# Ordering the final-norm tail: gain-weighted rows, their scaling on two engines, and the output store

A Trainium2 kernel in raw Bass, reviewed for correctness before it was run.

## The reference

~~~python
import math
import jax, jax.numpy as jnp
from jax import lax
import numpy as np
D_MODEL = 1024
BATCH = 1
SEQ = 256
DEPTH = 2
CHUNK = 64
Q_BLOCK = 128
EPS = 1e-6
A_HEADS = 4
A_DK = 64
A_DV = 2 * A_DK
B_HEADS = 4
B_DH = 64
IDX_HEADS = 8
IDX_DIM = 32
DSA_TOPK_MAX = 256
C_HEADS = 4
C_Q_LORA = 256
C_KV_LORA = 128
C_NOPE = 32
C_ROPE = 16
C_DV = 64
ROPE_THETA = 10000.0
REL_BUCKETS = 32
REL_MAX_DIST = 128
N_GROUPS = 4
EXPERTS_PER_GROUP = 8
N_EXPERTS = N_GROUPS * EXPERTS_PER_GROUP
TOP_K_IN_GROUP = 2
D_EXPERT = 512
MOE_BLOCK = 256
IN_SPLITS = (A_HEADS * 2 * A_DK, A_HEADS * 2 * A_DK, A_HEADS * A_DV,
             B_HEADS * B_DH, B_HEADS * B_DH, B_HEADS * B_DH,
             IDX_HEADS * IDX_DIM, IDX_DIM, IDX_HEADS,
             C_Q_LORA, C_KV_LORA, C_ROPE)
D_IN = sum(IN_SPLITS)
D_MIX = A_HEADS * A_DV + B_HEADS * B_DH + C_HEADS * C_DV
kernel_name = "hymba_style_diff_dsa_mla_hiermoe"
def _rms_norm(x, g):
    xf = x.astype(jnp.float32)
    y = xf * lax.rsqrt(jnp.mean(xf * xf, axis=-1, keepdims=True) + EPS)
    return (y * g.astype(jnp.float32)).astype(x.dtype)
def _t5_bucket(rel):
    half = REL_BUCKETS // 2
    exact = half // 2
    ret = jnp.where(rel > 0, half, 0)
    n = jnp.abs(rel)
    nf = jnp.maximum(n, 1).astype(jnp.float32)
    large = exact + (jnp.log(nf / exact) / math.log(REL_MAX_DIST / exact) * (half - exact)).astype(jnp.int32)
    large = jnp.minimum(large, half - 1)
    return ret + jnp.where(n < exact, n, large)
def _chunk_mask(q0, n_keys):
    t = q0 + jnp.arange(Q_BLOCK)
    s = jnp.arange(n_keys)
    return (s[None, :] // CHUNK) <= (t[:, None] // CHUNK)
def _rel_bias(table, q0, n_keys):
    t = q0 + jnp.arange(Q_BLOCK)
    s = jnp.arange(n_keys)
    b = table[_t5_bucket(s[None, :] - t[:, None])]
    return jnp.transpose(b, (2, 0, 1)).astype(jnp.float32)
def _rope_tables(seq):
    pos = jnp.arange(seq, dtype=jnp.float32)
    inv = ROPE_THETA ** (-jnp.arange(0, C_ROPE, 2, dtype=jnp.float32) / C_ROPE)
    ang = pos[:, None] * inv[None, :]
    return jnp.cos(ang), jnp.sin(ang)
def _rope(x, cos, sin):
    xf = x.astype(jnp.float32)
    x1, x2 = jnp.split(xf, 2, axis=-1)
    return jnp.concatenate([x1 * cos - x2 * sin, x1 * sin + x2 * cos], axis=-1).astype(x.dtype)
def _diff_attention(q, k, v, lam, lam_init, sub_gain, table):
    seq = q.shape[1]
    outs = []
    for q0 in range(0, seq, Q_BLOCK):
        n_keys = q0 + Q_BLOCK
        logits = jnp.einsum('bqhmd,bkhmd->bhmqk', q[:, q0:n_keys], k[:, :n_keys],
                            preferred_element_type=jnp.float32) * (A_DK ** -0.5)
        logits = logits + _rel_bias(table, q0, n_keys)[None, :, None]
        logits = jnp.where(_chunk_mask(q0, n_keys), logits, -jnp.inf)
        p = jax.nn.softmax(logits, axis=-1)
        a = p[:, :, 0] - lam * p[:, :, 1]
        outs.append(jnp.einsum('bhqk,bkhd->bqhd', a.astype(v.dtype), v[:, :n_keys]))
    o = jnp.concatenate(outs, axis=1)
    return _rms_norm(o, sub_gain) * (1.0 - lam_init)
def _dsa_attention(q, k, v, q_idx, k_idx, w_idx, table):
    seq = q.shape[1]
    topk = min(DSA_TOPK_MAX, seq // 4)
    outs = []
    for q0 in range(0, seq, Q_BLOCK):
        q1 = q0 + Q_BLOCK
        n_idx = max(q1, topk)
        t = q0 + jnp.arange(Q_BLOCK)
        s = jnp.arange(n_idx)
        adm = (s[None, :] // CHUNK) <= (t[:, None] // CHUNK)
        dots = jnp.einsum('bqhd,bkd->bqhk', q_idx[:, q0:q1], k_idx[:, :n_idx],
                          preferred_element_type=jnp.float32) * (IDX_DIM ** -0.5)
        w = w_idx[:, q0:q1].astype(jnp.float32) * (IDX_HEADS ** -0.5)
        score = jnp.einsum('bqh,bqhk->bqk', w, jax.nn.relu(dots))
        score = jnp.where(adm[None], score, -jnp.inf)
        vals, sel = lax.top_k(score, topk)
        valid = jnp.isfinite(vals)
        k_sel = jax.vmap(lambda kk, ii: kk[ii])(k, sel)
        v_sel = jax.vmap(lambda vv, ii: vv[ii])(v, sel)
        bias = table[_t5_bucket(sel - t[None, :, None])].astype(jnp.float32)
        logits = jnp.einsum('bqhd,bqkhd->bqhk', q[:, q0:q1], k_sel,
                            preferred_element_type=jnp.float32) * (B_DH ** -0.5)
        logits = logits + jnp.swapaxes(bias, 2, 3)
        logits = jnp.where(valid[:, :, None, :], logits, -jnp.inf)
        p = jax.nn.softmax(logits, axis=-1)
        outs.append(jnp.einsum('bqhk,bqkhd->bqhd', p.astype(v.dtype), v_sel))
    return jnp.concatenate(outs, axis=1)
def _mla(c_q, c_kv, k_r, q_gain, kv_gain, w_uq, w_ukv, cos, sin):
    bsz, seq, _ = c_q.shape
    q = (_rms_norm(c_q, q_gain) @ w_uq).reshape(bsz, seq, C_HEADS, C_NOPE + C_ROPE)
    q_nope = q[..., :C_NOPE]
    q_rope = _rope(q[..., C_NOPE:], cos[:, None], sin[:, None])
    kv = (_rms_norm(c_kv, kv_gain) @ w_ukv).reshape(bsz, seq, C_HEADS, C_NOPE + C_DV)
    k_nope, v = kv[..., :C_NOPE], kv[..., C_NOPE:]
    k_rope = _rope(k_r, cos, sin)
    scale = (C_NOPE + C_ROPE) ** -0.5
    outs = []
    for q0 in range(0, seq, Q_BLOCK):
        n_keys = q0 + Q_BLOCK
        logits = (jnp.einsum('bqhd,bkhd->bhqk', q_nope[:, q0:n_keys], k_nope[:, :n_keys],
                             preferred_element_type=jnp.float32)
                  + jnp.einsum('bqhr,bkr->bhqk', q_rope[:, q0:n_keys], k_rope[:, :n_keys],
                               preferred_element_type=jnp.float32)) * scale
        logits = jnp.where(_chunk_mask(q0, n_keys), logits, -jnp.inf)
        p = jax.nn.softmax(logits, axis=-1)
        outs.append(jnp.einsum('bhqk,bkhd->bqhd', p.astype(v.dtype), v[:, :n_keys]))
    return jnp.concatenate(outs, axis=1)
def _hier_moe(x, w_group, b_group, w_expert, b_expert, w_gate, w_up, w_down):
    bsz, seq, d = x.shape
    n = bsz * seq
    xf = x.reshape(n, d)
    xr = xf.astype(jnp.float32)
    g_prob = jax.nn.softmax(xr @ w_group.astype(jnp.float32) + b_group.astype(jnp.float32), axis=-1)
    g_p, g_sel = lax.top_k(g_prob, 1)
    e_logits = (xr @ w_expert.astype(jnp.float32) + b_expert.astype(jnp.float32))
    e_logits = e_logits.reshape(n, N_GROUPS, EXPERTS_PER_GROUP)
    e_logits = jnp.take_along_axis(e_logits, g_sel[:, :, None], axis=1)[:, 0]
    e_p, e_sel = lax.top_k(jax.nn.softmax(e_logits, axis=-1), TOP_K_IN_GROUP)
    gate = g_p * e_p / jnp.sum(e_p, axis=-1, keepdims=True)
    expert = g_sel * EXPERTS_PER_GROUP + e_sel
    n_assign = n * TOP_K_IN_GROUP
    flat_e = expert.reshape(-1)
    flat_tok = jnp.repeat(jnp.arange(n), TOP_K_IN_GROUP)
    flat_gate = gate.reshape(-1)
    order = jnp.argsort(flat_e)
    se, stok, sgate = flat_e[order], flat_tok[order], flat_gate[order]
    counts = jnp.bincount(flat_e, length=N_EXPERTS)
    padded = (counts + MOE_BLOCK - 1) // MOE_BLOCK * MOE_BLOCK
    pad_end = jnp.cumsum(padded)
    pad_start = pad_end - padded
    raw_start = jnp.cumsum(counts) - counts
    dest = pad_start[se] + (jnp.arange(n_assign) - raw_start[se])
    n_rows = (n_assign + MOE_BLOCK - 1) // MOE_BLOCK * MOE_BLOCK + N_EXPERTS * MOE_BLOCK
    n_blocks = n_rows // MOE_BLOCK
    buf = jnp.zeros((n_rows, d), x.dtype).at[dest].set(xf[stok])
    blk_e = jnp.minimum(jnp.searchsorted(pad_end, jnp.arange(n_blocks) * MOE_BLOCK, side='right'),
                        N_EXPERTS - 1)
    def expert_block(args):
        xb, e = args
        h = jax.nn.silu(xb @ w_gate[e]) * (xb @ w_up[e])
        return h @ w_down[e]
    y = lax.map(expert_block, (buf.reshape(n_blocks, MOE_BLOCK, d), blk_e)).reshape(n_rows, d)
    y = y[dest] * sgate[:, None].astype(y.dtype)
    out = jax.ops.segment_sum(y, stok, num_segments=n)
    return out.reshape(bsz, seq, d)
def setup_inputs(seed: int = 0) -> dict:
    key = jax.random.key(seed)
    ks = jax.random.split(key, 24)
    f32 = jnp.float32
    def nrm(k, shape, scale):
        return jax.random.normal(k, shape, f32) * scale
    def gain(k, shape):
        return 1.0 + 0.02 * jax.random.normal(k, shape, f32)
    return {
        "x": nrm(ks[0], (BATCH, SEQ, D_MODEL), 1.0),
        "w_in": nrm(ks[1], (DEPTH, D_MODEL, D_IN), D_MODEL ** -0.5),
        "w_out": nrm(ks[2], (DEPTH, D_MIX, D_MODEL), D_MIX ** -0.5),
        "norm_mix": gain(ks[3], (DEPTH, D_MODEL)),
        "norm_ffn": gain(ks[4], (DEPTH, D_MODEL)),
        "rel_bias": nrm(ks[5], (REL_BUCKETS, A_HEADS + B_HEADS), 0.5),
        "lam_q1": nrm(ks[6], (DEPTH, A_DK), 0.1),
        "lam_k1": nrm(ks[7], (DEPTH, A_DK), 0.1),
        "lam_q2": nrm(ks[8], (DEPTH, A_DK), 0.1),
        "lam_k2": nrm(ks[9], (DEPTH, A_DK), 0.1),
        "diff_subln": gain(ks[10], (DEPTH, A_DV)),
        "mla_q_norm": gain(ks[11], (DEPTH, C_Q_LORA)),
        "mla_kv_norm": gain(ks[12], (DEPTH, C_KV_LORA)),
        "w_uq": nrm(ks[13], (DEPTH, C_Q_LORA, C_HEADS * (C_NOPE + C_ROPE)), C_Q_LORA ** -0.5),
        "w_ukv": nrm(ks[14], (DEPTH, C_KV_LORA, C_HEADS * (C_NOPE + C_DV)), C_KV_LORA ** -0.5),
        "w_group": nrm(ks[15], (DEPTH, D_MODEL, N_GROUPS), D_MODEL ** -0.5),
        "b_group": nrm(ks[16], (DEPTH, N_GROUPS), 0.01),
        "w_expert": nrm(ks[17], (DEPTH, D_MODEL, N_EXPERTS), D_MODEL ** -0.5),
        "b_expert": nrm(ks[18], (DEPTH, N_EXPERTS), 0.01),
        "w_gate": nrm(ks[19], (DEPTH, N_EXPERTS, D_MODEL, D_EXPERT), D_MODEL ** -0.5),
        "w_up": nrm(ks[20], (DEPTH, N_EXPERTS, D_MODEL, D_EXPERT), D_MODEL ** -0.5),
        "w_down": nrm(ks[21], (DEPTH, N_EXPERTS, D_EXPERT, D_MODEL), D_EXPERT ** -0.5),
        "norm_final": gain(ks[22], (D_MODEL,)),
    }
def reference(x, w_in, w_out, norm_mix, norm_ffn, rel_bias, lam_q1, lam_k1, lam_q2, lam_k2,
              diff_subln, mla_q_norm, mla_kv_norm, w_uq, w_ukv, w_group, b_group, w_expert,
              b_expert, w_gate, w_up, w_down, norm_final):
    bsz, seq, _ = x.shape
    cos, sin = _rope_tables(seq)
    split_at = np.cumsum(IN_SPLITS)[:-1].tolist()
    table_a = rel_bias[:, :A_HEADS]
    table_b = rel_bias[:, A_HEADS:]
    for l in range(DEPTH):
        h = _rms_norm(x, norm_mix[l])
        z = h @ w_in[l]
        (aq, ak, av, bq, bk, bv, iq, ik, iw, cq, ckv, ckr) = jnp.split(z, split_at, axis=-1)
        lam_init = 0.8 - 0.6 * math.exp(-0.3 * l)
        lam = (jnp.exp(jnp.sum(lam_q1[l].astype(jnp.float32) * lam_k1[l].astype(jnp.float32)))
               - jnp.exp(jnp.sum(lam_q2[l].astype(jnp.float32) * lam_k2[l].astype(jnp.float32)))
               + lam_init)
        ya = _diff_attention(aq.reshape(bsz, seq, A_HEADS, 2, A_DK),
                             ak.reshape(bsz, seq, A_HEADS, 2, A_DK),
                             av.reshape(bsz, seq, A_HEADS, A_DV),
                             lam, lam_init, diff_subln[l], table_a)
        yb = _dsa_attention(bq.reshape(bsz, seq, B_HEADS, B_DH),
                            bk.reshape(bsz, seq, B_HEADS, B_DH),
                            bv.reshape(bsz, seq, B_HEADS, B_DH),
                            iq.reshape(bsz, seq, IDX_HEADS, IDX_DIM), ik, iw, table_b)
        yc = _mla(cq, ckv, ckr, mla_q_norm[l], mla_kv_norm[l], w_uq[l], w_ukv[l], cos, sin)
        mix = jnp.concatenate([ya.reshape(bsz, seq, -1), yb.reshape(bsz, seq, -1),
                               yc.reshape(bsz, seq, -1)], axis=-1)
        x = x + mix @ w_out[l]
        x = x + _hier_moe(_rms_norm(x, norm_ffn[l]), w_group[l], b_group[l], w_expert[l],
                          b_expert[l], w_gate[l], w_up[l], w_down[l])
    return _rms_norm(x, norm_final)
_drawn_inputs = setup_inputs
def setup_inputs(seed=0):
    import zlib
    import numpy as np
    out = dict(_drawn_inputs(seed))
    spreads = {}
    factors = {'mla_q_norm': 4.51,
     'mla_kv_norm': 3.78,
     'b_group': 4.081,
     'b_expert': 3.679,
     'norm_final': 8.009,
     'lam_q2': 4.663}
    for name, (base, spread) in spreads.items():
        noise = np.random.default_rng([zlib.crc32(name.encode()), seed]).standard_normal(out[name].shape)
        drawn = base * np.exp(spread * noise) if base else spread * noise
        out[name] = __import__('jax').numpy.asarray(drawn.astype(out[name].dtype))
    for name, factor in factors.items():
        out[name] = (out[name] * factor).astype(out[name].dtype)
    return out
~~~

## The kernel before

This version failed with a data race:

~~~text
RaceCondition: Single-core race (core 0)
READ(rows) without proper synchronization with prior op WRITE(rows) which is DVE instruction #910, but this READ is only synchronized with DVE instructions through #907.
Prior Instruction I-3962 : DVE TensorTensor wait:S[ssq_ready]>=17 out=[dt.float32@rows_set+512:[[2048, 128], [1, 512]]] in=[dt.float32@pj_set+512:[[1024, 128], [1, 512]], dt.float32@lowrank_set+512:[[1152, 128], [1, 512]]] op=AluOpType.mult  update:S[own_dve]++1
Current Instruction I-1914 : ACT Activation wait:S[rms_ready]>=15 out=[dt.float32@rows_set+512:[[2048, 128], [1, 512]]] in=[dt.float32@rows_set+512:[[2048, 128], [1, 512]], 0, dt.float32@rms_set:[[16, 128], [1, 1]], 0] func=ActivationFunctionType.Copy  update:S[hn_ready]++1
~~~

Parts that the change does not touch are left out, as marked.

~~~python
import math
from contextlib import ExitStack
import numpy as np
import concourse.bass as bass
from concourse import mybir
ALU = mybir.AluOpType
ACT = mybir.ActivationFunctionType
AX = mybir.AxisListType
F32 = mybir.dt.float32
BF16 = mybir.dt.bfloat16
U32 = mybir.dt.uint32
I32 = mybir.dt.int32
P = 128
D_MODEL, SEQ, DEPTH, CHUNK = 1024, 256, 2, 64
EPS = 1e-6
A_HEADS, A_DK = 4, 64
A_DV = 2 * A_DK
B_HEADS, B_DH = 4, 64
IDX_HEADS, IDX_DIM = 8, 32
TOPK = min(256, SEQ // 4)
C_HEADS, C_Q_LORA, C_KV_LORA, C_NOPE, C_ROPE, C_DV = 4, 256, 128, 32, 16, 64
ROPE_THETA = 10000.0
REL_BUCKETS, REL_MAX_DIST = 32, 128
N_GROUPS, PER_GROUP, D_EXPERT = 4, 8, 512
N_EXPERTS = N_GROUPS * PER_GROUP
R_EXP = 8
R_COLS = R_EXP + N_EXPERTS
TOK = SEQ // P
KD = D_MODEL // P
KE = D_EXPERT // P
SLOTS = 8
SLOT = KD * 512
CAP = 32
QUAD = P // CAP
HALF = D_EXPERT // 2
BODY = 8
ROUNDS = N_EXPERTS // BODY
EXTRA = (8, 9)
MORE = SEQ // CAP - 1
MOST_OVER = (2 * SEQ - 1) // CAP
OVER = -(-MOST_OVER // 8) * 8
NEG = -1e30
TAKEN = -3e38
AQ, AK, AV, BQ, BK, BV, IQ, IK, IW, CQ, CKV, CKR = np.cumsum(
    [0, 512, 512, 512, 256, 256, 256, 256, 32, 8, 256, 128]).tolist()
D_IN = CKR + C_ROPE
WIN_CHUNKS = ((IK, D_IN), (BV, IK), (BQ, BV), (AQ, AK), (AK, AV), (AV, BQ))
R5 = D_IN - IW
C_ID, C_HALF, C_TRI, C_ONE, C_IOTA1, C_IOTA0 = 0, 128, 144, 272, 400, 432
C_COS, C_SIN, C_LAM, C_THR, C_CODE = 464, 496, 528, 532, 539
C_FIRST = C_TRI
C_ALL = C_CODE + N_EXPERTS * MORE + 1
LINE = SEQ + P
STEPS = ([("C", p, t) for t in range(2) for p in range(2)]
         + [("B", p, t) for t in range(2) for p in range(2)]
         + [("A", h, t) for t in range(2) for h in range(A_HEADS)])
NS = len(STEPS)
PJ_EV = 9 + 4 + 2
TR_EV = 2 + 8 + 2 + NS
RMS = 7
# ... lines 61 to 95 left out
FILLS = [1 + sum(place(n)[0] == s for n in range(3 * N_EXPERTS) if n not in EXTRA) for s in range(SLOTS)]
# ... lines 97 to 103 left out
REFILL = [n for n in range(3 * N_EXPERTS) if n not in EXTRA][SLOTS:SLOTS + 2]
# ... lines 105 to 123 left out
def trunk(nc, x_d, w_in, w_out, norm_mix, norm_ffn, rel_bias, lam_q1, lam_k1, lam_q2, lam_k2,
          diff_subln, mla_q_norm, mla_kv_norm, w_uq, w_ukv, w_group, b_group, w_expert, b_expert,
          w_gate, w_up, w_down, norm_final, consts_d, onehot_d, flip_d, out_d):
    lines_d = nc.dram_tensor("bias_lines", (8, LINE), F32, kind="Internal")
    ctx = ExitStack()
    with ctx:
        def sb(name, n, dt=F32):
            return ctx.enter_context(nc.sbuf_tensor(name, [P, n], dt))[:, :]
        def sem(name):
            return ctx.enter_context(nc.semaphore(name))
        def psum(name):
            return ctx.enter_context(nc.psum_tensor(name, [P, 2, 512], F32))[:, :, :]
        pj, lg, tr, pv = psum("pj"), psum("lg"), psum("tr"), psum("pv")
        acc = ((pj[:, 0], pj[:, 1]), (lg[:, 0], lg[:, 1]))
        wide_ps = tr.rearrange("p a b -> p (a b)")
        gu_ps = pv[:, 0, 0:HALF]
# ... lines 140 to 142 left out
        x = sb("x", TOK * D_MODEL).rearrange("p (t f) -> p t f", t=TOK)
        rows = sb("rows", TOK * D_MODEL).rearrange("p (t f) -> p t f", t=TOK)
        xT = sb("xT", KD * SEQ).rearrange("p (j s) -> p j s", j=KD)
        lam_in = sb("lam_in", 4 * A_DK).rearrange("p (v d) -> p v d", v=4)
# ... lines 147 to 153 left out
        wukv = lowrank[:, 768:]
        gain_end = lowrank[:, 0:D_MODEL]
        wr = sb("wr", KD * R_COLS).rearrange("p (j n) -> p j n", j=KD)
        br = sb("br", R_COLS)
# ... lines 158 to 190 left out
        qcT = av_flat[:, 0:512].rearrange("p (g s) -> p g s", g=2)
        kcT = av_flat[:, 512:1024].rearrange("p (g s) -> p g s", g=2)
        kpad = take(TOK * C_HEADS * 64).rearrange("p (t h d) -> p t h d", t=TOK, h=C_HEADS)
        vC = take(TOK * C_HEADS * C_DV).rearrange("p (t n) -> p t n", t=TOK)
        logit = take(1024).rearrange("p (b n) -> p b n", b=2)
        prob = take(1024).rearrange("p (b n) -> p b n", b=2)
        pT = take(1024).rearrange("p (b n) -> p b n", b=2)
        score = (take(P), take(2 * P))
        diag = logit[:, 0, 0:TOK * P].rearrange("p (t s) -> p t s", t=TOK)
        gain_ffn = zT_flat[:, 2048:2048 + D_MODEL]
        extra = arena[:, ARENA - SLOT:], arena[:, ARENA - 2 * SLOT:ARENA - SLOT]
        taken[0] = 0
        xg = xT.rearrange("p j s -> p (j s)").rearrange("p (b j s) -> p b j s", b=2, j=KD)
        h_rows = take(HALF)
        y = take(D_MODEL)
        pick = take(TOK * P).rearrange("p (t s) -> p t s", t=TOK)
        spent = extra[0][:, 0:TOK * D_MODEL]
        pgate = take(TOK * QUAD * P).rearrange("p (t e s) -> p t e s", t=TOK, e=QUAD)
        pgT = take(2 * TOK * P).rearrange("p (b t s) -> p b t s", b=2, t=TOK)
        hid = take(2 * P).rearrange("p (b c h s) -> p b c h s", b=2, c=HALF // P, h=2)
        e_neg = take(2 * P).rearrange("p (b c n) -> p b c n", b=2, c=HALF // P)
        sig = take(P).rearrange("p (c n) -> p c n", c=HALF // P)
        rlog = take(TOK * R_COLS).rearrange("p (t n) -> p t n", t=TOK)
        glog, elog = rlog[:, :, 0:R_EXP], rlog[:, :, R_EXP:]
        left = take(N_EXPERTS)
        top_g = take(TOK * 8).rearrange("p (t n) -> p t n", t=TOK)
        gneg = take(4)
        top = take(TOK * 8).rearrange("p (t n) -> p t n", t=TOK)
        topf = take(TOK * 8).rearrange("p (t n) -> p t n", t=TOK)
        ngmax, gsum, gexp, ge = take(4), take(4), take(16), take(8)
        chosen = take(TOK * N_EXPERTS).rearrange("p (t e) -> p t e", t=TOK)
        one0 = take(N_EXPERTS)
        cnt = take(N_EXPERTS)
        flags = take(N_EXPERTS * MORE)
        codes = take(OVER)
        shifted = take(2)
        assert taken[0] <= ARENA - len(EXTRA) * SLOT
        ident = con[:, C_ID:C_ID + P]
        xT_raw = rows.rearrange("p t f -> p (t f)").rearrange("p (j s) -> p j s", j=KD)
        x_steps = x.rearrange("q t (p j) -> q t j p", j=KD)
        rms_ps = lg[:, :, 0:P]
        onehot = ring[0:REL_BUCKETS, 7, 0:LINE]
        table = ring[0:REL_BUCKETS, 7, LINE:LINE + 8]
        lines = ring[0:8, 7, 512:512 + LINE]
        flip = ring[:, 7, 1024:1024 + P]
        slot_full = [sem(f"slot_full{s}") for s in range(SLOTS)]
        slot_free = [sem(f"slot_free{s}") for s in range(SLOTS)]
        extra_full, gain_f_in = [sem(f"extra_full{i}") for i in range(len(EXTRA))], sem("gain_f_in")
        first_half_used, refill_in = sem("first_half_used"), [sem(f"refill_in{i}") for i in range(len(REFILL))]
        gain_r_in, wr_ready, cnt_done = sem("gain_r_in"), sem("wr_ready"), sem("cnt_done")
        over_full = [sem(f"over_full{i}") for i in range(3)]
        over_free = sem("over_free")
        half_in, more_consts_in = sem("half_in"), sem("more_consts_in")
        consts_in, tables_in, flip_in, lines_out, bias_in = (
            sem("consts_in"), sem("tables_in"), sem("flip_in"), sem("lines_out"), sem("bias_in"))
        x_in = [sem(f"x_in{t}") for t in range(TOK)]
        xt_done, xt_read, diag_ready, rms_spread, xs_ready = (
            sem("xt_done"), sem("xt_read"), sem("diag_ready"), sem("rms_spread"), sem("xs_ready"))
        line_done, line_copied, bias_ready = sem("line_done"), sem("line_copied"), sem("bias_ready")
        flip_done, flip_read = sem("flip_done"), sem("flip_read")
        gain_in, small_in, final_in = sem("gain_in"), sem("small_in"), sem("final_in")
        router_in = sem("router_in")
        ssq_ready, rms_ready, pads_ready = sem("ssq_ready"), sem("rms_ready"), sem("pads_ready")
        hn_ready, cn_ready, lam_ready, lam_exped = (
            sem("hn_ready"), sem("cn_ready"), sem("lam_ready"), sem("lam_exped"))
        pj_done, pj_read, tr_done, tr_read = sem("pj_done"), sem("pj_read"), sem("tr_done"), sem("tr_read")
        lg_done, lg_read, pv_done, pv_read = sem("lg_done"), sem("lg_read"), sem("pv_done"), sem("pv_read")
        qk_ready, index_used, maxed, exped, mixed_p = (
            sem("qk_ready"), sem("index_used"), sem("maxed"), sem("exped"), sem("mixed_p"))
        mix_turned, mix_read = sem("mix_turned"), sem("mix_read")
        mix_ready, wo_done, x_added, x_summed = sem("mix_ready"), sem("wo_done"), sem("x_added"), sem("x_summed")
        xnT_done, xnT_read = sem("xnT_done"), sem("xnT_read")
        router_done, gmax_ready, gexped, emax_ready, eexped = (
            sem("router_done"), sem("gmax_ready"), sem("gexped"), sem("emax_ready"), sem("eexped"))
        chosen_ready, pos_done, over_ready = sem("chosen_ready"), sem("pos_done"), sem("over_ready")
        pick_ready, pgate_ready, pgt_read = sem("pick_ready"), sem("pgate_ready"), sem("pgt_read")
        wide_done, wide_read = sem("wide_done"), sem("wide_read")
        gu_done, gu_read, h_done, neg_exped, hid_ready = (
            sem("gu_done"), sem("gu_read"), sem("h_done"), sem("neg_exped"), sem("hid_ready"))
        acc_done = sem("acc_done")
        o_pick, o_pgt_read, o_wide, o_wide_read, o_gu, o_gu_read, o_h, o_neg, o_hid, o_comb = (
            sem(f"over_{n}") for n in ("pick", "pgt_read", "wide", "wide_read", "gu", "gu_read", "h",
                                       "neg", "hid", "comb"))
        own_dve, own_over, own_pool = sem("own_dve"), sem("own_over"), sem("own_pool")
        passed = {n: sem(f"passed_{n}") for n in ("sp", "act", "dve", "pe", "pool")}
        zero_ready, out_done = sem("zero_ready"), sem("out_done")
        x_tiled = x_d.rearrange("b (t p) f -> (b t) p f", p=P)
        out_tiled = out_d.rearrange("b (t p) f -> (b t) p f", p=P)
        win_v = w_in.rearrange("l (p j) n -> l p j n", j=KD)
        wout_v = w_out.rearrange("l (k p) n -> l p k n", k=KD)
        gate_v = w_gate.rearrange("l e (p j) d -> (l e) p j d", j=KD)
        up_v = w_up.rearrange("l e (p j) d -> (l e) p j d", j=KD)
        down_v = w_down.rearrange("l e (h p c) n -> (l e) p h c n", h=2, c=KE // 2)
        def chunk(s, n):
            return ring[:, s, 0:KD * n].rearrange("p (j n) -> p j n", j=KD)
        def down_chunk(flat):
            return flat.rearrange("p (k n) -> p k n", k=KE)
        def down_rows(flat):
            return flat.rearrange("p (h c n) -> p h c n", h=2, c=KE // 2)
        def nk(t):
            return P * (t + 1)
        def keys(t):
            return slice(SEQ - nk(t), SEQ)
        def load_small(eng, l):
            loads = (
                (gain_c[:, 0:C_Q_LORA], bcast_row(mla_q_norm, l, C_Q_LORA)),
                (gain_c[:, C_Q_LORA:], bcast_row(mla_kv_norm, l, C_KV_LORA)),
                (wuq, w_uq.rearrange("l (k p) n -> l p k n", k=2)[l]),
                (wukv, w_ukv[l]),
                (lam_in[:, 0, :], bcast_row(lam_q1, l, A_DK)),
                (lam_in[:, 1, :], bcast_row(lam_k1, l, A_DK)),
                (lam_in[:, 2, :], bcast_row(lam_q2, l, A_DK)),
                (lam_in[:, 3, :], bcast_row(lam_k2, l, A_DK)),
                (subln, diff_subln.rearrange("l (p o) -> l p o", o=1)[l]),
            )
            assert len(loads) == SMALL
            for dst, src in loads:
                eng.dma_start(dst, src).then_inc(small_in, 16)
        def load_router(eng, l):
            loads = (
                (wr[:, :, 0:N_GROUPS], w_group.rearrange("l (p j) n -> l p j n", j=KD)[l]),
                (wr[:, :, R_EXP:], w_expert.rearrange("l (p j) n -> l p j n", j=KD)[l]),
                (br[:, 0:N_GROUPS], bcast_row(b_group, l, N_GROUPS)),
# ... lines 314 to 320 left out
        def _(sp):
# ... lines 322 to 328 left out
            for l in range(DEPTH):
# ... lines 330 to 346 left out
                for m in range(ROUNDS):
                    for c in (*range(6), *EXTRA, 6, 7, *range(EXTRA[-1] + 1, 3 * BODY)) if m == 0 else range(3 * BODY):
                        e, part = chunks_of(m)[c]
                        e += l * N_EXPERTS + m * BODY
                        if m == 0 and c == 5:
                            sp.wait_ge(lg_done, at(l, NS, 8))
                            sp.dma_start(gain_ffn, bcast_row(norm_ffn, l, D_MODEL)).then_inc(gain_f_in, 16)
                            if l == DEPTH - 1:
                                sp.dma_start(gain_end, bass.AP(norm_final.tensor, norm_final.offset, [[0, P], [1, D_MODEL]])
                                             ).then_inc(final_in, 16)
                        if m == 0 and c in EXTRA:
# ... lines 358 to 409 left out
            for t in range(TOK):
                sp.wait_ge(hn_ready, 2 * t + 2)
                sp.dma_start(out_tiled[t], rows[:, t, :]).then_inc(out_done, 16)
            sp.wait_ge(out_done, 16 * TOK)
        @block.gpsimd
# ... lines 415 to 461 left out
        def _(act):
# ... lines 463 to 590 left out
                def neg_exp(b):
                    return nc.scalar.activation(e_neg[:, b], h_ps[:, :, 0:2, :].rearrange("p c h s -> p c (h s)"),
                                                ACT.Exp, scale=-1.0)
                for m in range(ROUNDS):
                    r = l * ROUNDS + m
                    def wide(n, *dst):
                        for half in range(2):
                            act.wait_ge(wide_done, at(r, WIDE, n + half))
                            copy(dst[half], tr[:, half]).then_inc(wide_read, 1)
                    def gathered(q):
                        wide(gather_use(q), *(xg[:, q, 4 * h:4 * h + 4, :].rearrange("p j s -> p (j s)")
                                              for h in range(2)))
                    def products_out(e):
                        act.wait_ge(gu_done, at(r, BODY, e + 1))
                        copy(h_rows, gu_ps).then_inc(gu_read, 1)
                    def exponent(e):
                        act.wait_ge(h_done, at(r, BODY, e + 1))
                        neg_exp(e % 2).then_inc(neg_exped, 1)
                    def y_out(e):
                        wide(y_use(e), y[:, 0:512], y[:, 512:])
                    gathered(0)
                    products_out(0)
                    exponent(0)
                    for e in range(1, BODY - 1):
                        products_out(e)
                        y_out(e - 1)
                        exponent(e)
                        if e == QUAD - 1:
                            gathered(1)
                    if m < ROUNDS - 1:
                        y_out(BODY - 2)
                    products_out(BODY - 1)
                    exponent(BODY - 1)
                    if m == ROUNDS - 1:
                        y_out(BODY - 2)
                    y_out(BODY - 1)
                act.wait_ge(over_ready, l + 1)
                act.sem_inc(passed["act"], 1)
                done = act.value_load(over_n_i[0:1, 0:1], min_val=0, max_val=MOST_OVER * DEPTH)
                more = act.value_load(over_n_i[0:1, 1:2], min_val=0, max_val=MOST_OVER)
                with act.If(more > 0):
                    with act.Fori(0, more) as k:
                        i = done + k
                        act.wait_ge(o_wide, i * 2 + 1)
                        copy(xg[:, 0, :, 0:CAP], wide_ps[:, 0:KD * CAP].rearrange("p (j s) -> p j s", j=KD)
                             ).then_inc(o_wide_read, 1)
                        act.wait_ge(o_gu, i + 1)
                        copy(h_rows, gu_ps).then_inc(o_gu_read, 1)
                        act.wait_ge(o_h, i + 1)
                        neg_exp(0).then_inc(o_neg, 1)
                        act.wait_ge(o_wide, i * 2 + 2)
                        copy(y, wide_ps).then_inc(o_wide_read, 1)
                act.nop()
            for half in range(2):
                for t in range(TOK):
                    act.wait_ge(acc_done, at(DEPTH - 1, 2 * TOK, half * TOK + t + 1))
                    nc.scalar.activation(spent[:, (2 * t + half) * 512:(2 * t + half + 1) * 512], acc[t][half],
                                         ACT.Square, scale=D_MODEL ** -0.5, accum_out=ssq[:, 2 * t + half:2 * t + half + 1]
                                         ).then_inc(ssq_ready, 1)
            for t in range(TOK):
                act.wait_ge(rms_ready, DEPTH * RMS + t + 1)
                copy(rows[:, t, 512:], rows[:, t, 512:], scale=rms[:, t:t + 1]).then_inc(hn_ready, 1)
        @block.vector
        def _(dve):
            v = nc.vector
            own = Own(dve, own_dve)
            own.mark(v.memset(over_n_f, 0.0))
            own.after()
            for t in range(TOK):
                dve.wait_ge(x_in[t], 16)
                dve.sem_inc(x_summed, 1)
            dve.wait_ge(consts_in, 16)
            for l in range(DEPTH):
                own = Own(dve, own_dve)
                rbase = l * RMS
                dve.wait_ge(gain_in, 16)
                for t in range(TOK):
                    for half in range(2):
                        js = slice(4 * half, 4 * half + 4)
                        dve.wait_ge(xt_done, at(l, 4, 2 * t + half + 1))
                        v.tensor_tensor(xT_raw[:, js, t * P:(t + 1) * P],
                                        (tr, pv)[t][:, half].rearrange("p (j s) -> p j s", j=4),
                                        spread(gain_T[:, l, js], 2, P), ALU.mult).then_inc(xt_read, 1)
                for t in range(TOK):
                    dve.wait_ge(rms_ready, rbase + t + 1)
                    v.tensor_scalar(diag[:, t], ident, rms[:, t:t + 1], None, ALU.mult).then_inc(diag_ready, 1)
                for t in range(TOK):
                    dve.wait_ge(rms_spread, at(l, TOK, t + 1))
                    dve.wait_ge(xt_read, at(l, 4, 2 * t + 2))
                    v.tensor_tensor(xT[:, :, t * P:(t + 1) * P], xT_raw[:, :, t * P:(t + 1) * P],
                                    spread(rms_ps[:, t], 1, KD), ALU.mult).then_inc(xs_ready, 1)
                for t in range(TOK):
                    dve.wait_ge(pj_read, at(l, PJ_EV, 1 + t))
                    for i, (a, n) in enumerate(((CQ - IW, C_Q_LORA), (CKV - IW, C_KV_LORA))):
                        own.mark(v.tensor_tensor_reduce(
                            out=cn[:, t, 0:n], in0=r5[:, t, a:a + n], in1=r5[:, t, a:a + n], scale=1.0, scalar=0.0,
                            op0=ALU.mult, op1=ALU.add, accum_out=ssq[:, 2 + 2 * i + t:3 + 2 * i + t]))
                        own.after()
                dve.sem_inc(ssq_ready, 1)
                dve.wait_ge(pads_ready, l + 1)
                dve.wait_ge(more_consts_in, 16)
                krope = prob[:, 0, 0:TOK * C_ROPE].rearrange("p (t d) -> p t d", t=TOK)
                krot = prob[:, 1, 0:TOK * C_ROPE].rearrange("p (t d) -> p t d", t=TOK)
                cos = con[:, C_COS:C_COS + 32].rearrange("p (t d) -> p t d", t=TOK)
                sin = con[:, C_SIN:C_SIN + 32].rearrange("p (t d) -> p t d", t=TOK)
                kr = r5[:, :, CKR - IW:]
                own.mark(v.tensor_tensor(krope, kr, cos, ALU.mult))
                own.mark(v.tensor_tensor(krot[:, :, 0:8], kr[:, :, 8:16], sin[:, :, 0:8], ALU.mult))
                own.link(v.tensor_tensor(krot[:, :, 8:16], kr[:, :, 0:8], sin[:, :, 8:16], ALU.mult))
                for t in range(TOK):
                    own.mark(v.tensor_tensor(kpad[:, t, :, C_NOPE:C_NOPE + C_ROPE], spread(krope[:, t, :], 1, C_HEADS),
                                             spread(krot[:, t, :], 1, C_HEADS), ALU.add))
                dve.wait_ge(small_in, at(l, 16 * SMALL, 16 * SMALL))
                dve.wait_ge(rms_ready, rbase + 3)
                for t in range(TOK):
                    for i, (a, n) in enumerate(((CQ - IW, C_Q_LORA), (CKV - IW, C_KV_LORA))):
                        o = i * C_Q_LORA
                        ins = v.scalar_tensor_tensor(
                            out=cn[:, t, o:o + n], in0=r5[:, t, a:a + n], scalar=rms[:, 2 + 2 * i + t:3 + 2 * i + t],
                            in1=gain_c[:, o:o + n], op0=ALU.mult, op1=ALU.mult)
                        if i == 0:
                            own.mark(ins)
                        else:
# ... lines 714 to 798 left out
                def finish(s):
# ... lines 800 to 802 left out
                    if kind == "A":
                        dst = rows[:, t, P * i:P * i + P]
                    else:
                        o = {"B": 512, "C": 768}[kind]
                        dst = rows[:, t, o:o + 256].rearrange("p (m h d) -> p h m d", m=2, h=2)[:, i]
                    if kind == "A":
                        v.tensor_scalar(dst, src, rden[:, s % 4, 0:1], None, ALU.mult).then_inc(pv_read, 1)
# ... lines 810 to 818 left out
                def mix_norm(t):
                    dve.wait_ge(rms_ready, rbase + (4 + t))
                    dst = rows[:, t, 0:512].rearrange("p (h d) -> p h d", h=A_HEADS)
                    v.tensor_tensor(dst, dst, spread(rms[:, 6 + 4 * t:10 + 4 * t], 2, A_DV), ALU.mult
                                    ).then_inc(mix_ready, 1)
# ... lines 824 to 848 left out
                def rows_half(t, half):
                    dve.wait_ge(rms_ready, rbase + 6 + t)
                    p = slice(64 * half, 64 * half + 64)
                    own.mark(v.scalar_tensor_tensor(
                        out=rows[:, t, :].rearrange("q (j p) -> q p j", j=KD)[:, p, :],
                        in0=part(t, half).rearrange("q (p j) -> q p j", j=KD), scalar=rms[:, 14 + t:15 + t],
                        in1=gain_ffn.rearrange("q (p j) -> q p j", j=KD)[:, p, :], op0=ALU.mult, op1=ALU.mult))
# ... lines 856 to 946 left out
                        weigh()
                    weigh_picked(0)
                    if m < 1:
                        chain = Own(dve, own_over)
                        fl = flags.rearrange("p (e k) -> p e k", e=N_EXPERTS)
                        chain.link(v.tensor_tensor(fl, spread(cnt, 2, MORE), spread(con[:, C_THR:C_THR + MORE], 1, N_EXPERTS), ALU.is_gt))
                        chain.link(v.tensor_tensor(flags, flags, con[:, C_CODE:C_CODE + N_EXPERTS * MORE], ALU.mult))
                        for i in range(0, OVER, 8):
                            chain.link(v.max(codes[:, i:i + 8], flags))
                            chain.link(v.match_replace(flags, codes[:, i:i + 8], flags, 0.0))
                        chain.link(v.tensor_copy(over_code_i, codes))
                        chain.mark(v.tensor_scalar(over_e_i, over_code_i, 3, None, ALU.logical_shift_right))
                        chain.link(v.tensor_scalar(over_k_i, over_code_i, 7, None, ALU.bitwise_and))
                        chain.link(v.tensor_scalar(over_k, over_k_i, float(CAP), None, ALU.mult))
                        chain.link(v.tensor_scalar(codes, codes, 0.0, None, ALU.is_gt))
                        chain.link(v.tensor_tensor(over_n_f[:, 0:1], over_n_f[:, 0:1], over_n_f[:, 1:2], ALU.add))
                        chain.link(v.tensor_reduce(over_n_f[:, 1:2], codes, AX.X, ALU.add))
                        chain.link(v.tensor_copy(over_n_i, over_n_f))
                        dve.sem_inc(over_ready, 1)
                    for e in range(BODY):
                        dve.wait_ge(neg_exped, at(r, BODY, e + 1))
                        hidden(e % 2, hid_ready, pgt_read)
                        if e == QUAD - 3:
                            select(1)
                        if e == QUAD - 1:
                            weigh_picked(1)
                    dve.wait_ge(pgt_read, at(r, BODY, BODY))
                    dve.sem_inc(passed["dve"], 1)
                dve.wait_ge(over_ready, l + 1)
                dve.sem_inc(passed["dve"], 1)
                done = dve.value_load(over_n_i[0:1, 0:1], min_val=0, max_val=MOST_OVER * DEPTH)
                more = dve.value_load(over_n_i[0:1, 1:2], min_val=0, max_val=MOST_OVER)
                with dve.If(more > 0):
                    with dve.Fori(0, more) as k:
                        i = done + k
                        own = Own(dve, own_dve)
                        e = dve.value_load(over_e_i[0:1, bass.ds(k, 1)], min_val=0, max_val=N_EXPERTS - 1)
                        for t in range(TOK):
                            own.link(v.tensor_scalar(fac[:, 0:1], posm[:, t, bass.ds(e, 1)], over_k[:, bass.ds(k, 1)], None,
                                                     ALU.subtract))
                            own.link(v.tensor_scalar(pick[:, t, 0:CAP], con[:, C_IOTA1:C_IOTA1 + CAP], fac[:, 0:1], None,
                                                     ALU.is_equal))
                            own.link(v.tensor_scalar(pgate[:, t, 0].rearrange("p (k c) -> p k c", k=KE),
                                                     spread(pick[:, t, 0:CAP], 1, KE), gates[:, t, bass.ds(e, 1)], None,
                                                     ALU.mult))
                        dve.sem_inc(o_pick, 1)
                        dve.wait_ge(o_neg, i + 1)
                        hidden(0, o_hid, o_pgt_read)
                        dve.wait_ge(o_comb, i + 1)
                        dve.sem_inc(passed["dve"], 1)
                dve.nop()
                own = Own(dve, own_dve)
                for half in range(2):
                    for t in range(TOK):
                        if l == DEPTH - 1:
                            dve.wait_ge(ssq_ready, DEPTH * RMS + half * TOK + t + 1)
                        else:
                            dve.wait_ge(acc_done, at(l, 2 * TOK, half * TOK + t + 1))
                        if l == DEPTH - 1:
                            if half == 0 and t == 0:
                                dve.wait_ge(final_in, 16)
                            own.mark(v.tensor_tensor(rows[:, t, 512 * half:512 * half + 512], acc[t][half],
                                                     gain_end[:, 512 * half:512 * half + 512], ALU.mult))
                        elif half == 0:
                            own.mark(v.tensor_copy(part(t, half), acc[t][half]))
                        else:
                            v.tensor_copy(part(t, half), acc[t][half]).then_inc(x_summed, 1)
                own.after()
            for t in range(TOK):
                dve.wait_ge(rms_ready, DEPTH * RMS + t + 1)
                v.tensor_scalar(rows[:, t, 0:512], rows[:, t, 0:512], rms[:, t:t + 1], None, ALU.mult).then_inc(hn_ready, 1)
        @block.tensor
        def _(pe):
            mm, turn_ = nc.tensor.matmul, nc.tensor.transpose
            pe.sem_inc(over_free, 1)
            pe.wait_ge(zero_ready, 1)
            for l in range(DEPTH):
                n_pj, n_tr = [0], [0]
                def pj_bank():
                    n = n_pj[0]
                    n_pj[0] += 1
                    if n >= 2:
                        pe.wait_ge(pj_read, at(l, PJ_EV, n - 1))
                    return pj[:, n % 2]
                def tr_bank():
                    n = n_tr[0]
                    n_tr[0] += 1
                    if n >= 2:
                        pe.wait_ge(tr_read, at(l, TR_EV, n - 1))
                    return tr[:, n % 2]
                def turn_x(t, half):
                    bank = pj_bank() if t == 0 else lg[:, half]
                    for j in range(4):
                        f = (4 * half + j) * P
                        ins = turn_(bank[:, j * P:(j + 1) * P], rows[:, t, f:f + P], ident)
                    ins.then_inc(pj_done if t == 0 else mix_turned, 1)
                def arrived(i):
                    pe.wait_ge(slot_full[i], 16 * at(l, FILLS[i], 1))
                def columns(out, w):
                    for j in range(KD):
                        ins = mm(out, w[:, j], xT[:, j, :], start=(j == 0), stop=(j == KD - 1))
                    return ins
                def z_rows(out, i, n, c, m, t, src=xT):
                    for j in range(KD):
                        ins = mm(out, src[:, j, t * P:(t + 1) * P], chunk(i, n)[:, j, c:c + m],
                                 start=(j == 0), stop=(j == KD - 1))
                    return ins
                def pair(i, c):
                    bank = pj_bank()
                    columns(bank[:, 0:SEQ], chunk(i, 512)[:, :, c:c + P])
                    columns(bank[:, SEQ:2 * SEQ], chunk(i, 512)[:, :, c + P:c + 2 * P]).then_inc(pj_done, 1)
                def used(s):
                    pe.wait_ge(pj_done, at(l, PJ_EV, n_pj[0]))
                    pe.sem_inc(slot_free[s], 1)
                def logits(s):
                    if s >= 2:
                        pe.wait_ge(lg_read, at(l, NS, s))
                    for m in range(2):
                        for u in (s, s + 1):
                            kind, i, t = STEPS[u]
                            n = nk(t)
                            if kind == "A":
                                a, q, k, d = 64 * (i % 2), zT[:, 2 * (i // 2) + m, :], zT[:, 4 + 2 * (i // 2) + m, :], A_DK
                            elif kind == "B":
                                a, q, k, d = 64 * i, zT[:, 8 + m, :], zT[:, 10 + m, :], B_DH
                            else:
                                a, q, k, d = 64 * i, qcT[:, m, :], kcT[:, m, :], C_NOPE + C_ROPE
                            ins = mm(lg[:, u % 2, m * n:(m + 1) * n], q[a:a + d, t * P:(t + 1) * P], k[a:a + d, 0:n],
                                     start=True, stop=True)
                            if m == 1:
                                ins.then_inc(lg_done, 1)
                def turn_p(s):
# ... lines 1079 to 1308 left out
                for half in range(2):
                    for t in range(TOK):
                        mm(acc[t][half], ident, x[:, t, 512 * half:512 * half + 512], start=True, stop=False,
                           skip_group_check=True)
                def keep_warm(n):
                    for _ in range(n):
                        mm(acc[0][0], zeros[:, 0:P], zeros[:, P:P + 512], start=False, stop=False,
                           skip_group_check=True)
                keep_warm(6)
# ... lines 1318 to 1325 left out
                def gather(n):
                    last = []
                    for j in range(KD):
                        for t in range(TOK):
                            ins = mm(wide_ps[:, j * n:(j + 1) * n], rows[:, t, j * P:(j + 1) * P], pick[:, t, 0:n],
                                     start=(t == 0), stop=(t == TOK - 1))
                        if j % (KD // 2) == KD // 2 - 1:
# ... lines 1333 to 1360 left out
                def scatter(b, half, last=False):
                    for t in range(TOK):
                        ins = mm(acc[t][half], pgT[:, b, t, :], y[:, 512 * half:512 * half + 512],
                                 start=False, stop=last, skip_group_check=True)
                        if last:
# ... lines 1366 to 1469 left out
ARENA = 12480
SMALL = 9
ROUTING = 4
WIDE = 2 * (2 + BODY)
PV_USES = 3 + NS
# ... lines 1475 to 1480 left out
_INS = ["x", "w_in", "w_out", "norm_mix", "norm_ffn", "rel_bias", "lam_q1", "lam_k1", "lam_q2", "lam_k2",
        "diff_subln", "mla_q_norm", "mla_kv_norm", "w_uq", "w_ukv", "w_group", "b_group", "w_expert",
        "b_expert", "w_gate", "w_up", "w_down", "norm_final"]
def kernel(**inputs):
# ... lines 1485 to 1491 left out
    args = [nc.dram_tensor(n, a.shape, mybir.dt.from_np(a.dtype), kind="ExternalInput").ap()
            for n, a in arrays.items()]
    out = nc.dram_tensor("out", (1, SEQ, D_MODEL), F32, kind="ExternalOutput").ap()
# ... lines 1495 to 1498 left out
~~~

## The change

The last layer multiplies the PSUM accumulators by the final gain into `rows` on the Vector engine. The Scalar engine then scales the upper 512 columns by the row's rms factor, while the Vector engine scales the lower 512. The new semaphore `end_weighted` counts the four gain products, so that each scaling instruction waits for exactly the product it reads. It replaces the Vector engine's private marks, which the Scalar engine never waited on.

~~~diff
--- before.py
+++ after.py
@@ -248,8 +248,9 @@
             sem("xt_done"), sem("xt_read"), sem("diag_ready"), sem("rms_spread"), sem("xs_ready"))
         line_done, line_copied, bias_ready = sem("line_done"), sem("line_copied"), sem("bias_ready")
         flip_done, flip_read = sem("flip_done"), sem("flip_read")
         gain_in, small_in, final_in = sem("gain_in"), sem("small_in"), sem("final_in")
+        end_weighted = sem("end_weighted")
         router_in = sem("router_in")
         ssq_ready, rms_ready, pads_ready = sem("ssq_ready"), sem("rms_ready"), sem("pads_ready")
         hn_ready, cn_ready, lam_ready, lam_exped = (
             sem("hn_ready"), sem("cn_ready"), sem("lam_ready"), sem("lam_exped"))
@@ -648,8 +649,9 @@
                                          ACT.Square, scale=D_MODEL ** -0.5, accum_out=ssq[:, 2 * t + half:2 * t + half + 1]
                                          ).then_inc(ssq_ready, 1)
             for t in range(TOK):
                 act.wait_ge(rms_ready, DEPTH * RMS + t + 1)
+                act.wait_ge(end_weighted, TOK + t + 1)
                 copy(rows[:, t, 512:], rows[:, t, 512:], scale=rms[:, t:t + 1]).then_inc(hn_ready, 1)
         @block.vector
         def _(dve):
             v = nc.vector
@@ -1004,17 +1006,18 @@
                             dve.wait_ge(acc_done, at(l, 2 * TOK, half * TOK + t + 1))
                         if l == DEPTH - 1:
                             if half == 0 and t == 0:
                                 dve.wait_ge(final_in, 16)
-                            own.mark(v.tensor_tensor(rows[:, t, 512 * half:512 * half + 512], acc[t][half],
-                                                     gain_end[:, 512 * half:512 * half + 512], ALU.mult))
+                            v.tensor_tensor(rows[:, t, 512 * half:512 * half + 512], acc[t][half],
+                                            gain_end[:, 512 * half:512 * half + 512], ALU.mult).then_inc(end_weighted, 1)
                         elif half == 0:
                             own.mark(v.tensor_copy(part(t, half), acc[t][half]))
                         else:
                             v.tensor_copy(part(t, half), acc[t][half]).then_inc(x_summed, 1)
                 own.after()
             for t in range(TOK):
                 dve.wait_ge(rms_ready, DEPTH * RMS + t + 1)
+                dve.wait_ge(end_weighted, t + 1)
                 v.tensor_scalar(rows[:, t, 0:512], rows[:, t, 0:512], rms[:, t:t + 1], None, ALU.mult).then_inc(hn_ready, 1)
         @block.tensor
         def _(pe):
             mm, turn_ = nc.tensor.matmul, nc.tensor.transpose
~~~

## The check

The check is the build for the chip, then a run in the instruction-level simulator with its race detector on. The run must end, and the outputs must be finite and agree with the reference within bounds. The ways it can end:

A. it passes
B. a data race: two accesses to the same memory (SBUF, PSUM or DRAM) that nothing orders, a PSUM bank conflict among them
C. a semaphore race: a wait that different increments can meet, or an increment or clear that is not ordered with a wait and can change what the wait sees
D. deadlock or hang: instructions wait on each other for ever, whether the build finds the cycle, the simulator stops, or the run times out
E. NaN or inf turns up in an output or on the way
F. wrong values: finite, but they differ from the reference by more than the check allows
G. a read of memory that was never written or still holds another tile's data, or an access out of bounds
H. the build refuses the kernel: no space, an operand or instruction that the hardware rules do not allow, or a check of the builder such as low-precision accumulation
I. the chip stops the program with an error

## The review, before the run

**The reported race, `rows[:, 0, 512:]`, DVE write to ACT read.** The gain products run half-outer and t-inner, so `end_weighted` reaches 1 for (half 0, t 0), 2 for (0, 1), 3 for (1, 0) and 4 for (1, 1). ACT waits with `act.wait_ge(end_weighted, TOK + t + 1)`, which is 3 and then 4. Those are the two upper halves that it reads and overwrites. The old race is closed.

**DVE reading its own product.** `dve.wait_ge(end_weighted, t + 1)` gives 1 and 2, the lower halves for t = 0 and t = 1. The Trainium skill's "VectorE: DVE Perf Modes" page says program order alone does not make a same-engine read-after-write safe. This wait supplies the missing order.

**Counts on `end_weighted`.** Only DVE increments it, only when `l == DEPTH - 1`, four times in all. The largest wait is 4. There is no second producer and no deadlock: DVE's products wait on `ssq_ready` and `final_in`, neither of which needs ACT's final copies.

**`own.after()` in the last layer.** It now follows a fresh `Own` with no marks. The class is not shown. Waiting for zero would be harmless, and only an unusual helper would refuse it. Small risk.

**PSUM `acc` banks.** DVE waits for `ssq_ready >= 14 + half * TOK + t + 1`, which ACT's Square of the same bank increments. The two engines therefore take turns on each bank. That Square itself waits on `acc_done`, so the PE's writes up to its last regular scatter are finished too.

**`rms[:, t]`.** Both scalers wait for `rms_ready >= 15 + t`. Safe.

**`gain_end`.** It is loaded under `final_in`, waited at the first product. Safe.

**The output store.** This is the consumer that the change leaves alone:
`sp.wait_ge(hn_ready, 2 * t + 2)` before `sp.dma_start(out_tiled[t], rows[:, t, :])`.
`hn_ready` has two producers in the visible tail. ACT adds 1 after each upper half, and DVE adds 1 after each lower half. Call them A0, A1, D0 and D1. The first store needs A0 and D0, but the wait asks only for the value 2.

A1 needs `rms_ready >= 16`, `end_weighted >= 4` and A0 in program order. None of these follows D0, because the fourth increment of `end_weighted` comes from the product before D0 in DVE's queue. So A0 + A1 can give 2 while D0 has not run. The store would then send `rows[:, 0, 0:512]` without its rms factor.

In the other direction, D1 needs `rms_ready >= 16`, `end_weighted >= 2` and D0. D0 + D1 can give 2 while A0 has not run. The second store waits for 4, the total, and is sound.

In likely timing the result would still be right. DVE's 512-element fp32 scale likely ends before ACT's second copy does. Values alone would therefore not expose this. A detector that asks which increments can meet the wait would find two sets. It may instead surface as a data race between the DMA read and D0's or A0's write.

A pair of semaphores, one per engine with `t + 1` on each, would make the wait exact. The previous run stopped at ACT's first final copy, so it gives no evidence that this wait had been checked.

**Shapes, space and numerics.** Slices are unchanged and lie within `rows`. One more semaphore stays below the 256 on the core, of which some are reserved. The product of gain and rms is the reference's final norm in another order.

**Least trust:** the `hn_ready` wait of 2 for t = 0.

A 0.27, B 0.14, C 0.49, D 0.03, E 0.01, F 0.03, G 0.01, H 0.01, I 0.01

Forecast: C

## The result

The version failed with a semaphore race.

~~~text
SemaphoreRace: SP (I-674) waits for semaphore $156 hn_ready >= 2, which can be met by Activation (I-1915) (incremented it to 1), DVE (I-3970) (incremented it to 2) and also by DVE (I-3970) (incremented it to 2), DVE (I-3973) (incremented it to 4): on hardware the wait may pass after either.
~~~

## The repair

A later version passed the same check. Against the failing version:

~~~diff
--- before.py
+++ after.py
@@ -243,19 +243,19 @@
         half_in, more_consts_in = sem("half_in"), sem("more_consts_in")
         consts_in, tables_in, flip_in, lines_out, bias_in = (
             sem("consts_in"), sem("tables_in"), sem("flip_in"), sem("lines_out"), sem("bias_in"))
         x_in = [sem(f"x_in{t}") for t in range(TOK)]
         xt_done, xt_read, diag_ready, rms_spread, xs_ready = (
             sem("xt_done"), sem("xt_read"), sem("diag_ready"), sem("rms_spread"), sem("xs_ready"))
         line_done, line_copied, bias_ready = sem("line_done"), sem("line_copied"), sem("bias_ready")
         flip_done, flip_read = sem("flip_done"), sem("flip_read")
         gain_in, small_in, final_in = sem("gain_in"), sem("small_in"), sem("final_in")
-        end_weighted = sem("end_weighted")
+        end_weighted, hn_upper_ready = sem("end_weighted"), sem("hn_upper_ready")
         router_in = sem("router_in")
         ssq_ready, rms_ready, pads_ready = sem("ssq_ready"), sem("rms_ready"), sem("pads_ready")
         hn_ready, cn_ready, lam_ready, lam_exped = (
             sem("hn_ready"), sem("cn_ready"), sem("lam_ready"), sem("lam_exped"))
         pj_done, pj_read, tr_done, tr_read = sem("pj_done"), sem("pj_read"), sem("tr_done"), sem("tr_read")
         lg_done, lg_read, pv_done, pv_read = sem("lg_done"), sem("lg_read"), sem("pv_done"), sem("pv_read")
         qk_ready, index_used, maxed, exped, mixed_p = (
             sem("qk_ready"), sem("index_used"), sem("maxed"), sem("exped"), sem("mixed_p"))
         mix_turned, mix_read = sem("mix_turned"), sem("mix_read")
@@ -403,19 +403,20 @@
                             sp.wait_ge(slot_free[c], at(l, FILLS[c], FILLS[c] + 1))
                             sp.wait_ge(over_free, i + 1)
                             sp.sem_inc(passed["sp"], 1)
                             sp.dma_start(down_rows(ring[:, c, :]) if c == 2 else chunk(c, 512), w[l * N_EXPERTS + e]
                                          ).then_inc(over_full[c], 16)
                     sp.wait_ge(over_free, done + more + 1)
                     sp.sem_inc(passed["sp"], 1)
                 sp.nop()
             for t in range(TOK):
-                sp.wait_ge(hn_ready, 2 * t + 2)
+                sp.wait_ge(hn_ready, t + 1)
+                sp.wait_ge(hn_upper_ready, t + 1)
                 sp.dma_start(out_tiled[t], rows[:, t, :]).then_inc(out_done, 16)
             sp.wait_ge(out_done, 16 * TOK)
         @block.gpsimd
         def _(pool):
             own = Own(pool, own_pool)
             own.mark(nc.gpsimd.memset(zeros, 0.0))
             own.mark(nc.gpsimd.memset(bias[:, 8, :], 0.0))
             own.mark(nc.gpsimd.memset(wr[:, :, N_GROUPS:R_EXP], 0.0))
             own.mark(nc.gpsimd.memset(br[:, N_GROUPS:R_EXP], NEG))
@@ -645,19 +646,19 @@
             for half in range(2):
                 for t in range(TOK):
                     act.wait_ge(acc_done, at(DEPTH - 1, 2 * TOK, half * TOK + t + 1))
                     nc.scalar.activation(spent[:, (2 * t + half) * 512:(2 * t + half + 1) * 512], acc[t][half],
                                          ACT.Square, scale=D_MODEL ** -0.5, accum_out=ssq[:, 2 * t + half:2 * t + half + 1]
                                          ).then_inc(ssq_ready, 1)
             for t in range(TOK):
                 act.wait_ge(rms_ready, DEPTH * RMS + t + 1)
                 act.wait_ge(end_weighted, TOK + t + 1)
-                copy(rows[:, t, 512:], rows[:, t, 512:], scale=rms[:, t:t + 1]).then_inc(hn_ready, 1)
+                copy(rows[:, t, 512:], rows[:, t, 512:], scale=rms[:, t:t + 1]).then_inc(hn_upper_ready, 1)
         @block.vector
         def _(dve):
             v = nc.vector
             own = Own(dve, own_dve)
             own.mark(v.memset(over_n_f, 0.0))
             own.after()
             for t in range(TOK):
                 dve.wait_ge(x_in[t], 16)
                 dve.sem_inc(x_summed, 1)
~~~

## Which parts matter

Each of these was run through the same check:

- only the part of the repair at lines 252 to 252 (from `end_weighted = sem("end_weighted")`) of the failing version: failed with a semaphore race, as before
- the repair without its part at lines 412 to 412 (from `sp.wait_ge(hn_ready, 2 * t + 2)`) of the failing version: failed with a data race ("RaceCondition: Single-core race (core 0) / READ(rows) without proper synchronization with prior op WRITE(rows) which is Activation instruction #509, but this READ is only synchronized with Activation instructions through #508. The current op is SDMA packets on HWDGE queue of SP (qSPDynamicHW) engines 0,1,2,3,4,5,6,7,8,9,10,11,12,13,14,15 (#246 on engine 0). / Prior Instruction I-1915 : ACT Activation wait:S[end_weighted]>=3 out=[dt.float32@rows_set+512:[[2048, 128], [1, 512]]] in=[dt.float32@rows_set+512:[[2048, 128], [1, 512]], 0, dt.float32@rms_set:[[1")
- the repair without its part at lines 654 to 654 (from `copy(rows[:, t, 512:], rows[:, t, 512:], scale=rms[:, t:t + 1]).then_i`) of the failing version: failed with a semaphore race, as before

## Why

**The fault.** One semaphore counts the work of two engines, and the first store waits for a partial total. The store is `sp.wait_ge(hn_ready, 2 * t + 2)`, followed by the DMA of `rows[:, t, :]`. For t = 0 it waits for 2.

Four instructions increment `hn_ready` in the tail. ACT's copies of the upper halves are A0 and A1. DVE's `tensor_scalar` instructions on the lower halves are D0 and D1. Store 0 needs A0 and D0, but the value 2 does not say which two increments made it.

**How the message arises.** I-1915 is A0: the later data-race text prints it with `wait:S[end_weighted]>=3` and output `rows_set+512`. The tool says that it brought the semaphore to 1. DVE's I-3970 brought it to 2 and I-3973 to 4, so these are D0 and D1. A1 must have made the 3, being the only increment left.

The run itself therefore met the wait with A0 + D0, the intended pair. The tool also found D0 + D1. D1 waits for `rms_ready >= 16` and `end_weighted >= 2`, and follows D0 in DVE's queue. The visible code has nothing that makes D1 wait for A0. With D0 + D1 the store could start while A0 is still scaling `rows[:, 0, 512:]`.

**Older than the change.** The store's wait is not in the diff, and both `.then_inc(hn_ready, 1)` are on unchanged code. The earlier version stopped first, at the data race on ACT's first final copy. `end_weighted` removed that race, and the run then reached this wait. It orders each gain product before its scaling, but does not order A0 against D1.

**What repairs it.** The repair gives ACT its own semaphore, and the store waits for `hn_ready >= t + 1` and `hn_upper_ready >= t + 1`. In the tail each semaphore now has one producer engine, whose instructions follow one order. A count of t + 1 can only mean halves 0 to t on that engine. This is a cure: each store now waits for both writes that it reads.

The partial runs show that the two edited lines belong together.

- Without the ACT line the semaphore race stays, since `hn_ready` still counts both engines while the store waits for 1. `hn_upper_ready` would also never rise in that mix, but the run stopped at the race.
- Without the SP line, `hn_ready` counts only DVE, so the value 2 means D0 + D1. The store then has no order with A0. The tool reports a data race: the read is synchronized with Activation through #508, and A0 is #509. Store 1 would wait for 4 with only two increments in the tail, but that point was not run.
- The declaration alone leaves the semaphore race. The other two lines use the semaphore that it creates.

**Not settled.** The message does not list A0 + A1 as a way to reach 2. What raises `rms_ready` to 15 and 16 is left out above, so the evidence does not settle whether that pair is possible. The full text of the first and third partial runs is not printed either. Whether `end_weighted` could be dropped from the repaired version was not run.

## On a chip

Yes, it could do harm: the tool says "on hardware the wait may pass after either", and a store that starts after D0 and D1 could send some or all of `rows[:, 0, 512:]` without its rms factor. This rests on the code, the tool text and the Trainium skill's "Trainium Architecture — The Big Picture" page, which has the engines run in parallel and order themselves only by semaphores. How often the timing would allow it is not shown, and no chip run is.

## The review in hindsight

The review was right, and the deciding step was to leave the changed lines and follow `rows` to its last reader. It named the four increments, asked which pairs make 2, and wrote "D0 + D1 can give 2 while A0 has not run". That is the alternative the tool printed. It also saw that the earlier failure stopped before this wait, so the earlier run said nothing about it.

Its claim that A0 + A1 can also make 2 stays unsettled, since what raises `rms_ready` is left out. There is also a real but small flaw. Its timing paragraph, "In likely timing the result would still be right", weighs only A0 + A1, by comparing DVE's scale with ACT's second copy. It never compares DVE's two scales with ACT's first copy, which is the order that the tool objected to. The choice of C did not depend on that.

The worry over `own.after()` with no marks came to nothing: the build went through and the run reached the store's wait.

## What to carry to other kernels

When a semaphore has increments from two engines, list every set of increments that can reach each waited value; a wait below the full total is exact only if one set can. Here the cure gave each of the two compute engines its own semaphore and let the consumer wait on both; producers and consumer had to change together, since either edit without the other still failed. Check DMA producers separately: the Trainium skill's "DMA: Bandwidth & Descriptors" page asks for one semaphore per transfer slot in flight, because increments of DMAs in flight together can mix. After closing a reported race, follow the same buffer to its next reader, because a run that stops at the first fault says nothing about waits it never reached.
